# A change to a kernel

A Trainium2 kernel in Tile. Each change is traced through the code before it is run; then its result is given, and at the end why.

## The reference

~~~python
import numpy as np
def setup_inputs():
    batch = 8
    seq_len = 2048
    n_heads = 8
    d_head = 64
    return {
        "x": np.random.randn(batch, seq_len, n_heads, d_head).astype(np.float32),
        "cos": np.random.randn(seq_len, d_head // 2).astype(np.float32),
        "sin": np.random.randn(seq_len, d_head // 2).astype(np.float32),
    }
def reference(x: np.ndarray, cos: np.ndarray, sin: np.ndarray) -> np.ndarray:
    x1 = x[..., : x.shape[-1] // 2]
    x2 = x[..., x.shape[-1] // 2 :]
    cos = cos[None, :, None, :]
    sin = sin[None, :, None, :]
    out1 = x1 * cos - x2 * sin
    out2 = x1 * sin + x2 * cos
    return np.concatenate([out1, out2], axis=-1)
import numpy as _np_drawn
_drawn = setup_inputs
def setup_inputs():
    _np_drawn.random.seed(90595198)
    return _drawn()
~~~

## The kernel

This version passes the check below.

~~~python
import dataclasses
from contextlib import ExitStack
import concourse.bass as bass
import concourse.tile as tile
from concourse import bass_utils, mybir
from concourse._compat import with_exitstack
@with_exitstack
def kernel_body(
    ctx: ExitStack,
    tc: tile.TileContext,
    x: bass.AP,
    cos: bass.AP,
    sin: bass.AP,
    out: bass.AP,
):
    nc = tc.nc
    keep = tc.keep_in_program_order
    f32 = mybir.dt.float32
    PSUM = bass.MemoryType.PSUM
    B, S, H, D = x.shape
    Dh = D // 2
    P = 128
    HD = H * D
    R = S // P
    ROW = R * HD
    UNIT = 4 * HD
    NBUF = 5
    C = 512
    last = B - 1
    xv = x.rearrange("b (q r) h d -> b q (r h d)", q=P)
    ov = out.rearrange("b (q r) h d -> b q (r h d)", q=P)
    cos_src = cos.rearrange("(q r) d -> q r d", q=P)
    sin_src = sin.rearrange("(q r) d -> q r d", q=P)
    pool = ctx.enter_context(tc.tile_pool(name="sb", bufs=1))
    psum = ctx.enter_context(tc.tile_pool(name="ps", bufs=1, space=PSUM))
    def sb(name, shape):
        return pool.tile([P] + shape, f32, tag=name, name=name)
    cos_sb = sb("cos_sb", [R, Dh])
    sin_sb = sb("sin_sb", [R, Dh])
    sgn = sb("sgn", [R, 2, Dh])
    eye = sb("eye", [P])
    neye = sb("neye", [P])
    xts = [sb(f"xt{i}", [ROW]) for i in range(NBUF)]
    RING = 18
    t2 = sb("t2", [RING * HD])
    t1 = psum.tile([P, 5 * HD], f32, tag="t1", name="t1")
    cos_ps = psum.tile([P, R, Dh], f32, tag="cp", name="cos_ps")
    sin_ps = psum.tile([P, R, Dh], f32, tag="sp", name="sin_ps")
    o = psum.tile([P, HD], f32, tag="o", name="o")
    class Count:
        def __init__(self, name):
            self.sem = nc.alloc_semaphore(name)
            self.n = 0
        def by(self, ins, n=1):
            ins.then_inc(self.sem, n)
            self.n += n
            return self, self.n
    def wait(engine, point):
        engine.wait_ge(point[0].sem, point[1])
    crit = tc.tile_critical(no_gpsimd_drain=True)
    crit.__enter__()
    dve, prod, mm, act = (Count(n) for n in ("dve", "prod", "mm", "act"))
    pairs = [Count(f"pair{i}") for i in range(5)]
    landed = {}
    stored = {}
    read = [None] * RING
    known = {}
    def need(engine, *points):
        for count, v in points:
            if v > known.get((engine, count), 0):
                known[(engine, count)] = v
                engine.wait_ge(count.sem, v)
    age = [0] * RING
    tiles = 0
    def place(n, late):
        nonlocal tiles
        at = min(range(RING - n + 1), key=lambda i: max(age[i : i + n]))
        tiles += 1
        age[at : at + n] = [tiles + late] * n
        before = {}
        for p in filter(None, read[at : at + n]):
            before[p[0]] = max(p[1], before.get(p[0], 0))
        return at, list(before.items())
    def load(b):
        parts = [(0, 5), (5, 5), (10, 6)] if b == 0 else [(0, R)]
        if b >= NBUF:
            for point in stored[b - NBUF]:
                wait(nc.sync, point)
        for lo, n in parts:
            cols = slice(lo * HD, (lo + n) * HD)
            ins = nc.sync.dma_start(out=xts[b % NBUF][:, cols], in_=xv[b, :, cols])
            point = Count(f"ld{b}_{lo}").by(ins, 16)
            for r in range(lo, lo + n):
                landed[(b, r)] = point
            if b == 0 and lo == 0:
                cos_in = Count("cos_in").by(nc.sync.dma_start(out=cos_sb, in_=cos_src), 16)
        return cos_in if b == 0 else None
    def store(b, lo, n, needs):
        engine = nc.sync if b == last else nc.scalar
        for point in needs:
            wait(engine, point)
        cols = slice(lo * HD, (lo + n) * HD)
        ins = engine.dma_start(out=ov[b, :, cols], in_=xts[b % NBUF][:, cols])
        stored.setdefault(b, []).append(Count(f"st{b}_{lo}").by(ins, 16))
    sin_in = Count("sin_in").by(nc.scalar.dma_start(out=sin_sb, in_=sin_src), 16)
    cos_in = load(0)
    for b in range(1, NBUF):
        load(b)
    need(nc.gpsimd, prod.by(nc.gpsimd.memset(eye, 0.0)))
    eye_done = prod.by(
        nc.gpsimd.affine_select(
            out=eye,
            in_=eye,
            compare_op=mybir.AluOpType.not_equal,
            fill=1.0,
            base=0,
            pattern=[[-1, P]],
            channel_multiplier=1,
        )
    )
    wait(nc.scalar, sin_in)
    nsin_done = act.by(nc.scalar.mul(sgn[:, :, 0, :], sin_sb, -1.0))
    wait(nc.scalar, cos_in)
    wait(nc.scalar, landed[(0, 0)])
    known[(nc.vector, landed[(0, 0)][0])] = 16
    cos_done = act.by(nc.scalar.copy(cos_ps, cos_sb))
    sgn_done = act.by(nc.scalar.copy(sgn[:, :, 1, :], sin_sb))
    sin_done = act.by(nc.scalar.copy(sin_ps, sin_sb))
    wait(nc.scalar, eye_done)
    neye_done = act.by(nc.scalar.mul(neye, eye, -1.0))
    def repeat(table, n):
        dims = [table.ap[0][:], table.ap[1][:], [0, n]] + [d[:] for d in table.ap[2:]]
        return dataclasses.replace(table, ap=dims)
    def region(b, lo, n):
        return xts[b % NBUF][:, lo * HD : (lo + n) * HD]
    def products(at, n):
        return t2[:, at * HD : (at + n) * HD]
    def sines(b, lo, n, count, late):
        at, before = place(n, late)
        xt = region(b, lo, n)
        need(nc.gpsimd, *before, landed[(b, lo)])
        if (b, lo) == (0, 0):
            xu = xt.rearrange("p (g u d) -> p g u d", u=2, d=Dh)
            tu = products(at, n).rearrange("p (g u d) -> p g u d", u=2, d=Dh)
            for u, tab in ((1, sin_sb), (0, sgn[:, :, 0, :])):
                need(nc.gpsimd, sin_in if u else nsin_done)
                done = count.by(
                    nc.gpsimd.tensor_mul(
                        out=tu[:, :, u, :].rearrange("p (r h) d -> p r h d", h=H),
                        in0=xu[:, :, 1 - u, :].rearrange("p (r h) d -> p r h d", h=H),
                        in1=repeat(tab[:, lo : lo + n, :], H),
                    )
                )
            need(nc.gpsimd, sgn_done)
            return at, done
        x5 = xt.rearrange("p (r h u d) -> p r h u d", r=n, h=H, u=2)
        swapped = dataclasses.replace(
            x5, offset=x5.offset + Dh, ap=[d[:] for d in x5.ap[:3]] + [[-Dh, 2], x5.ap[4][:]]
        )
        out = products(at, n).rearrange("p (r h u d) -> p r h u d", r=n, h=H, u=2)
        ins = nc.gpsimd.tensor_mul(out=out, in0=swapped, in1=repeat(sgn[:, lo : lo + n], H))
        return at, count.by(ins)
    def times(out, table, b, lo, n):
        return nc.vector.tensor_mul(
            out=out.rearrange("p (r k d) -> p r k d", r=n, d=Dh),
            in0=region(b, lo, n).rearrange("p (r k d) -> p r k d", r=n, d=Dh),
            in1=repeat(table[:, lo : lo + n, :], 2 * H),
        )
    t1_read = cos_done
    copied = neye_done
    turn = 0
    def on_vector(b, lo, n):
        nonlocal t1_read, turn
        pair = pairs[turn]
        turn = (turn + 1) % len(pairs)
        at, done = sines(b, lo, n, pair, 0)
        need(nc.vector, landed[(b, lo)], t1_read)
        wait(nc.vector, pair.by(times(t1[:, : n * HD], cos_ps, b, lo, n)))
        t1_read = dve.by(
            nc.vector.tensor_add(out=region(b, lo, n), in0=t1[:, : n * HD], in1=products(at, n))
        )
        read[at : at + n] = [t1_read] * n
        return t1_read
    def on_tensor(b, lo, n, crossed=False):
        nonlocal copied
        if crossed:
            at, before = place(n, n // 2)
            need(nc.vector, landed[(b, lo)], *before, sin_done)
            need(nc.vector, dve.by(times(products(at, n), sin_ps, b, lo, n)))
        else:
            at, made = sines(b, lo, n, prod, n // 2)
            need(nc.vector, made)
            known[(nc.vector, landed[(b, lo)][0])] = 16
        wait(nc.tensor, dve.by(times(region(b, lo, n), cos_ps, b, lo, n)))
        xt, prods = region(b, lo, n), products(at, n)
        if crossed:
            xu, tu = (a.rearrange("p (g u d) -> p g u d", u=2, d=Dh) for a in (xt, prods))
            groups = [slice(j * 2 * H, (j + 1) * 2 * H) for j in range(n // 2)]
            work = [(xu[:, g, u], tu[:, g, 1 - u], eye if u else neye) for g in groups for u in range(2)]
        else:
            cols = [slice(j * HD, (j + 1) * HD) for j in range(n)]
            work = [(xt[:, c], prods[:, c], eye) for c in cols]
        for xj, tj, sign in work:
            wait(nc.tensor, copied)
            nc.tensor.matmul(o, eye, xj, start=True, stop=False)
            summed = mm.by(nc.tensor.matmul(o, sign, tj, start=False, stop=True))
            wait(nc.scalar, summed)
            src = o.rearrange("p (g d) -> p g d", d=Dh) if crossed else o
            copied = act.by(nc.scalar.copy(xj, src))
            read[at : at + n] = [summed] * n
        return copied
    PLANS = (
        "A5 A5 B1 A5",
        "C6 A5 A5",
        "B1 A5 A5 A5",
        "C6 A5 A5",
        "B1 A5 A5 A5",
        "B4 A5 A5 A2",
        "B1 A5 A5 A5",
        "B2 A5 A5 A4",
    )
    FIRST = [(0, 5), (5, 5), (10, 6)]
    LAST = [(0, 7), (7, 5), (12, 4)]
    wait(nc.tensor, eye_done)
    for b in range(B):
        plan, lo = [], 0
        for tile_ in PLANS[b].split():
            plan.append((tile_[0], lo, int(tile_[1])))
            lo += int(tile_[1])
        shares = {0: FIRST, last: LAST}.get(b, [(0, R)])
        done = {}
        for kind, lo, n in plan:
            point = on_vector(b, lo, n) if kind == "A" else on_tensor(b, lo, n, kind == "C")
            for r in range(lo, lo + n):
                done[r] = point
            while shares and all(r in done for r in range(shares[0][0], sum(shares[0]))):
                s0, sn = shares.pop(0)
                needs = {}
                for r in range(s0, s0 + sn):
                    count, v = done[r]
                    needs[count] = max(v, needs.get(count, 0))
                store(b, s0, sn, needs.items())
        if b + NBUF <= last:
            load(b + NBUF)
    for b in range(last + 1 - NBUF, B):
        for point in stored[b]:
            wait(nc.gpsimd, point)
    crit.__exit__(None, None, None)
_INS = ['x', 'cos', 'sin']
_OUTS = [((8, 2048, 8, 64), 'float32')]
def kernel(**inputs):
    import numpy as _np
    import concourse.bacc as _bacc
    import concourse.tile as _tile
    from concourse import mybir as _mybir
    from concourse.bass_utils import run_bass_kernel_spmd as _run
    nc = _bacc.Bacc("TRN2", target_bir_lowering=False, num_devices=1)
    arrays, args = {}, []
    for name in _INS:
        a = _np.ascontiguousarray(inputs[name])
        if a.dtype.kind in "iu":
            a = a.astype(_np.int64)
        arrays[f"in_{name}_dram"] = a
        args.append(nc.dram_tensor(f"in_{name}_dram", a.shape, _mybir.dt.from_np(a.dtype), kind="ExternalInput").ap())
    for i, (shape, dtype) in enumerate(_OUTS):
        dt = _mybir.dt.from_np(_np.dtype(dtype))
        args.append(nc.dram_tensor(f"out_{i}_dram", shape, dt, kind="ExternalOutput").ap())
    with _tile.TileContext(nc) as tc:
        kernel_body(tc, *args)
    r = _run(nc, [arrays], core_ids=[0])
    got = tuple(r.results[0][f"out_{i}_dram"] for i in range(len(_OUTS)))
    return got[0]
~~~

## The check

Each version is built for the chip and then run in the instruction-level simulator with its race detector on. The run must end, and the outputs must be finite and agree with the reference within bounds. A version can fail by a data race, a semaphore race, a deadlock, NaN or inf, wrong values, a read of memory that it has not written, or a refusal by the build. The simulator fills memory that was never written with NaN and refuses most reads of bytes that still belong to an earlier tile. Tile gives a tile its slot at its first write; tiles of one tag take their slots in the order in which the code first writes them, while other ready work may be reordered; a deadlock over slots is found when the kernel is built.

## Change 1, to the kernel above

~~~diff
--- before.py
+++ after.py
@@ -82,7 +82,7 @@
             before[p[0]] = max(p[1], before.get(p[0], 0))
         return at, list(before.items())
     def load(b):
-        parts = [(0, 5), (5, 5), (10, 6)] if b == 0 else [(0, R)]
+        parts = [(0, 4), (4, 4), (8, 8)] if b == 0 else [(0, R)]
         if b >= NBUF:
             for point in stored[b - NBUF]:
                 wait(nc.sync, point)
@@ -210,17 +210,18 @@
             read[at : at + n] = [summed] * n
         return copied
     PLANS = (
-        "A5 A5 B1 A5",
+        "A4 A4 A4 A4",
         "C6 A5 A5",
         "B1 A5 A5 A5",
         "C6 A5 A5",
         "B1 A5 A5 A5",
-        "B4 A5 A5 A2",
+        "B5 A4 A4 A3",
         "B1 A5 A5 A5",
         "B2 A5 A5 A4",
     )
-    FIRST = [(0, 5), (5, 5), (10, 6)]
-    LAST = [(0, 7), (7, 5), (12, 4)]
+    FIRST = [(0, 4), (4, 4), (8, 4), (12, 4)]
+    LAST = [(0, 7), (7, 5), (12, 2), (14, 2)]
+    VSLOT = 1
     wait(nc.tensor, eye_done)
     for b in range(B):
         plan, lo = [], 0
@@ -242,6 +243,12 @@
                 store(b, s0, sn, needs.items())
         if b + NBUF <= last:
             load(b + NBUF)
+    final = stored[last][-2][0].sem
+    for engine, slot in ((nc.vector, VSLOT), (nc.scalar, 0), (nc.gpsimd, 0)):
+        engine.addr_align(128, offset=slot)
+        engine.wait_ge(final, 16)
+        for _ in range(6):
+            engine.nop()
     for b in range(last + 1 - NBUF, B):
         for point in stored[b]:
             wait(nc.gpsimd, point)
~~~

### Trace

1. The hunks, in order.
- `parts` for batch 0 becomes rows 0-3, 4-7, 8-15: `xts[0]`, semaphores `ld0_0`, `ld0_4`, `ld0_8`, `landed`.
- `PLANS[0]` becomes "A4 A4 A4 A4" and `PLANS[5]` becomes "B5 A4 A4 A3": ring `t2`, PSUM `t1` and `o`, `pairs`, `copied`, `read`, `age`.
- `FIRST` gets four shares; `LAST` splits (12,4) into (12,2) and (14,2): semaphores `st0_*`, `st7_*`. New constant `VSLOT = 1`.
- A tail on Vector, Scalar and GpSimd: `addr_align`, a wait for 16 on `stored[last][-2]`, six nops each.

2. Loads against tiles, batch 0. Tiles start at rows 0, 4, 8, 12 with n = 4. Both `sines` and `on_vector` wait only on `landed[(b, lo)]`. Does a tile span two loads? Rows 0-3 lie in `ld0_0`, rows 4-7 in `ld0_4`, rows 8-11 and 12-15 both in `ld0_8`. Each load has its own `Count` and a wait for 16. The Trainium skill, DMA: Bandwidth & Descriptors, states that only the full 16 means all data landed, and warns against two transfers in flight on one semaphore; each has its own here. Vector skips `ld0_0` through `known[...] = 16`; it waits on `t1_read = cos_done`, which Scalar issues after `wait(nc.scalar, landed[(0, 0)])`. Every tile is covered.

3. Shapes. n = 4 gives `t1[:, :2048]` of 2560 columns; n = 3 gives 1536. The plans sum to 4+4+4+4 = 16 and 5+4+4+3 = 16. B5 is not crossed, so `work` holds five items of 512 columns, each one bank of `o`. No allocation changes. Count objects: 4 + 5 + 2, loads 3 + 7, stores 4 + 6 + 4, total 35, far below 256.

4. The ring `place`, RING = 18, run by hand; age written is `tiles + late`.
- Batch 0: slots 0-3 (age 1), 4-7 (2), 8-11 (3), 12-15 (4). All `read` entries are None, so `before` is empty, and these slots are fresh.
- Batch 1, C6: window maxima are 2 at i = 0..2, so slots 0-5, age 5+3 = 8. `before` keeps the larger `dve` value, the add of batch 0's second tile; Vector waits on it. A5: slots 6-10 (max 3), age 6. A5: slots 11-15 (max 4), age 7.
- Batch 2: B1 takes slot 16 (8); A5 6-10 (9); A5 11-15 (10); A5 0-4 (11), waiting on the last `summed` of C6.
- Batch 3: C6 takes 5-10 (max 9), age 15; A5 11-15 (13); A5 0-4 (14).
- Batch 4: B1 slot 17 (15); A5 11-15 (16); 0-4 (17); 5-9 (18).
- Batch 5: ages are 0-4: 17, 5-9: 18, 10: 15, 11-15: 16, 16: 8, 17: 15. B5 takes 10-14, age 19+2 = 21, `before` holding the `mm` point of slot 10 and the `dve` point of 11-14. A4 takes 0-3 (20); A4 takes 4-7 (21); A3 takes 15-17 (max 16).
Can a product overwrite a slot still being read? Every tile sets `read[at : at + n]` before the next `place`, and `need(nc.gpsimd, *before, ...)` waits per counter on the largest value. For B5 the stored point is the last `summed`; the Trainium skill, TensorE: Matmul & The Clock Gate, states that matmuls finish in program order, so it covers all five. Every point waited on belongs to an instruction written earlier, so no cycle forms.

5. The `pairs` semaphores get one increment from GpSimd and one from Vector, with Vector waiting for the sum. Can GpSimd run a round ahead and fill the count? Batch 0 uses pairs 0-3 and batch 1 uses pair 4, then pair 0. Pair 0 first reaches 3 (two GpSimd products, one `times`). Its reuse is at slots 11-15, whose `before` is the add of batch 0's fourth tile, which Vector issues after its wait on pair 0. Pair 4 is first used at batch 1, slots 6-10, and reused five A tiles later at batch 3, slots 11-15, behind the add of batch 2's second A tile. In general five consecutive A tiles of size 4 or 5 hold at least 20 slots, more than 18, so one of them reuses a slot and waits on a later add. The short case involves A3: A4, A4, A3, A5, A5 sum to 21, still above 18; GpSimd's waits bind all its later issues. With the sixth tile included the margin is wider. The reuse is ordered.

6. Removing B1 from batch 0. The first Tensor work is now C6. It waits on `copied = neye_done` before the first matmul, which covers `neye`, and `wait(nc.tensor, eye_done)` covers `eye`. Vector needs `sin_done` explicitly. `act` points are all from Scalar: nsin 1, cos 2, sgn 3, sin 4, neye 5. GpSimd's `need(nc.gpsimd, sgn_done)` still sits in the (0,0) branch, which the first A4 reaches. No wait went away that a remaining reader depends on.

7. Stores. Batch 0: each share equals one tile and waits on its add, `dve` 1 to 4 in turn, on Scalar. `load(5)` waits on all four `stored[0]` points before overwriting `xts[0]`. Those stores depend only on batch 0's Vector work, which needs nothing from Scalar after setup. Batch 7, "B2 A5 A5 A4": rows 0-1, 2-6, 7-11, 12-15. Share (0,7) fires after row 6, (7,5) after row 11; the `while` loop issues (12,2) and (14,2) together after the last add, disjoint columns, own semaphores. Rows 0-15 are all stored once. Batch 5's single store waits on the last `copied` of B5 and the add of A3.

8. The tail. `stored[last][-2]` is `(Count st7_12, 16)`, so `final` is its semaphore, incremented by one DMA by 16 and never cleared. Sync issues that store after waiting on the last add, which precedes the tail in Vector's stream; GpSimd's and Scalar's tails also follow all their work. The three waits are met by exactly one DMA. The nops touch no memory, and none carries an increment. GpSimd then waits on every store of batches 3-7, including `st7_14`. The definition of `addr_align` and whether `nop()` accepts no argument are not among the printed lines, and the Trainium skill does not say.

9. Weighing. No fault shows in the printed lines. The riskiest new access is the GpSimd product for B5 into slots 10-14, closed by `need(nc.gpsimd, *before, landed[(b, lo)])`, followed by the pair reuse of step 5. The open point is the `addr_align` call of step 8, which could only bring a build refusal. The result computed is unchanged in intent, with padding added at the end. The forecast is a pass.

Verdict before the run: it passes the check (chance of passing: 82 in 100).

### Result

The version passed the check.

## Why change 1 passed

A near version failed with a semaphore race:

~~~text
SemaphoreRace: Activation (I-471) waits for semaphore $133 st7_12 >= 1, which can be met part-way through SP (I-430) (incremented it to 16): on hardware the wait may pass before all of it has landed.
~~~

From that version to this one:

~~~diff
--- before.py
+++ after.py
@@ -216,10 +216,10 @@
         "C6 A5 A5",
         "B1 A5 A5 A5",
-        "B4 A5 A5 A2",
+        "B5 A4 A4 A3",
         "B1 A5 A5 A5",
         "B2 A5 A5 A4",
     )
     FIRST = [(0, 4), (4, 4), (8, 4), (12, 4)]
-    LAST = [(0, 7), (7, 5), (12, 4)]
+    LAST = [(0, 7), (7, 5), (12, 2), (14, 2)]
     VSLOT = 1
     wait(nc.tensor, eye_done)
@@ -244,8 +244,8 @@
         if b + NBUF <= last:
             load(b + NBUF)
-    final = stored[last][-1][0].sem
+    final = stored[last][-2][0].sem
     for engine, slot in ((nc.vector, VSLOT), (nc.scalar, 0), (nc.gpsimd, 0)):
         engine.addr_align(128, offset=slot)
-        engine.wait_ge(final, 1)
+        engine.wait_ge(final, 16)
         for _ in range(6):
             engine.nop()
~~~

The most fragile place is the new tail. `final = stored[last][-2][0].sem` resolves to `st7_12`, because `LAST` ends in (12, 2), (14, 2). One store from `nc.sync` adds 16 to that semaphore and nothing else increments it. The line that keeps the tail right is `engine.wait_ge(final, 16)`.

The rule comes from the Trainium skill, DMA: Bandwidth & Descriptors. A DMA runs on up to 16 engines that finish independently, and only the full 16 means all data landed.

The near version waited on the same `st7_12` with `engine.wait_ge(final, 1)`. The message agrees with the skill page: Activation (I-471) waits for >= 1, which SP (I-430) can meet part-way to 16. Vector and GpSimd held the same wait, but the message names only Scalar's. The index difference, `[-1]` against `[-2]`, is not the cause.

That early wait guarded only nops on Vector and Scalar, and GpSimd's closing loop still waits for 16 on every store of batches 3-7. Harm to data on a chip is therefore unlikely (not run).

The new plans also hold. The batch 0 tiles at rows 0, 4, 8 and 12 each lie inside one load, which matters because only `landed[(b, lo)]` is awaited. Ring reuse is ordered by `need(nc.gpsimd, *before, landed[(b, lo)])`, and for the crossed C6 tiles by `need(nc.vector, landed[(b, lo)], *before, sin_done)`. The simulator pass does not show behaviour on the chip.

The trace in hindsight. Step 8 decided it: it resolved `final` to `st7_12` and found the wait for 16 met by one DMA, under the rule that step 2 cited. The ring placements of step 4, the 35 semaphores of step 3 and the sum of 21 in step 5 all recount the same. Step 9 ranked the B5 product as the riskiest access, while the near version failed on the tail's wait value. Steps 8 and 9 rested on the unprinted definitions of `addr_align` and `nop()`, and "could only bring a build refusal" was a guess. The result settles that both calls build and run in the simulator.

To carry over. When a change adds a hand-written `wait_ge` on a semaphore that one DMA increments by 16 and nothing else increments, resolve which semaphore the index names and check that the value is the full 16 of that one DMA, even if only nops follow the wait.
